# A change to a kernel

A Trainium2 kernel in Tile. Each change is traced through the code before it is run; then its result is given, and at the end why.

## The inputs

From the reference program:

~~~python
D_MODEL = 2048
BATCH = 1
SEQ = 256
DEPTH = 2
EXPAND = 2
D_INNER = EXPAND * D_MODEL
CONV_K = 4
EPS = 1e-6
LRU_WIDTH = D_INNER // 2
LRU_BLOCKS = 16
LRU_BLOCK = LRU_WIDTH // LRU_BLOCKS
LRU_C = 8.0
MLSTM_WIDTH = D_INNER - LRU_WIDTH
MLSTM_HEADS = 4
MLSTM_DV = MLSTM_WIDTH // MLSTM_HEADS
MLSTM_DQK = MLSTM_DV // 2
MLSTM_CHUNK = 64
MLSTM_GATE_IN = MLSTM_HEADS * (2 * MLSTM_DQK + MLSTM_DV)
EVEN_IN = LRU_WIDTH + MLSTM_WIDTH + D_INNER
SSD_HEADDIM = 64
SSD_HEADS = D_INNER // SSD_HEADDIM
SSD_GROUPS = 8
SSD_HPG = SSD_HEADS // SSD_GROUPS
SSD_STATE = 128
SSD_CHUNK = 128
SSD_CONV_DIM = D_INNER + 2 * SSD_GROUPS * SSD_STATE
SSD_IN = D_INNER + SSD_CONV_DIM + SSD_HEADS
N_EVEN = (DEPTH + 1) // 2
N_ODD = DEPTH // 2
HEAD_DIM = 128
ATTN_WIDTH = D_MODEL // 2
N_Q_HEADS = ATTN_WIDTH // HEAD_DIM
N_KV_HEADS = max(1, N_Q_HEADS // 4)
GQA_GROUP = N_Q_HEADS // N_KV_HEADS
KV_WIDTH = N_KV_HEADS * HEAD_DIM
WINDOW = 128
BLOCK = 128
GMLP_HEAD_DIM = 128
CHUNK = 128
def setup_inputs(seed=0):
    out = dict(first_inputs(seed))
    for name, value in second_inputs(seed + 1).items():
        if name != "x":
            out[name + "_2"] = value
    return out
def setup_inputs(seed=0):
    import zlib
    import numpy as np
    out = dict(_drawn_inputs(seed))
    spreads = {}
    factors = {'e_lru_ba': 8.0,
     'e_lru_bx': 8.0,
     'e_conv_m_b': 6.547,
     'e_m_norm': 3.795,
     'norm1_g_2': 3.575,
     'q_norm_g_2': 8.0,
     'k_norm_g_2': 8.0,
     'sink_2': 8.0,
     'sgu_ln_g_2': 8.0,
     'sgu_ln_b_2': 8.0,
     'b_s_2': 7.673,
     'attn_out_g_2': 5.511,
     'sgu_out_g_2': 6.337,
     'norm2_g_2': 5.491,
     'conv_b_2': 8.0}
    for name, (base, spread) in spreads.items():
        noise = np.random.default_rng([zlib.crc32(name.encode()), seed]).standard_normal(out[name].shape)
        drawn = base * np.exp(spread * noise) if base else spread * noise
        out[name] = __import__('jax').numpy.asarray(drawn.astype(out[name].dtype))
    for name, factor in factors.items():
        out[name] = (out[name] * factor).astype(out[name].dtype)
    return out
~~~

## The kernel

This version passes the check below. Parts that the changes do not touch are left out, as marked.

~~~python
from contextlib import ExitStack
import numpy as np
import concourse.bass as bass
import concourse.tile as tile
from concourse import mybir
from concourse._compat import with_exitstack
from concourse.masks import make_identity
F32 = mybir.dt.float32
F32R = mybir.dt.float32r
AF = mybir.ActivationFunctionType
ALU = mybir.AluOpType
AX = mybir.AxisListType
# ... lines 13 to 17 left out
_WIDTHS = [
    ("e_norm", 16), ("cmw", 64), ("cmb", 16), ("wif", 256), ("bif", 8), ("clw", 64), ("clb", 16),
    ("lba", 16), ("lbx", 16), ("lam", 16), ("mnorm", 16), ("o_norm", 16), ("cw", 192), ("cb", 48),
# ... lines 21 to 27 left out
COL = {}
# ... lines 29 to 33 left out
FIRST = COL["wif"][0]
# ... lines 35 to 37 left out
def tile_kernel(ctx: ExitStack, tc: tile.TileContext, d: dict, out, stop_after=None):
    nc = tc.nc
    V, A, G, PE = nc.vector, nc.scalar, nc.gpsimd, nc.tensor
# ... lines 41 to 44 left out
    g2p = ctx.enter_context(tc.tile_pool(name="g2p", bufs=26))
    smp = ctx.enter_context(tc.tile_pool(name="smp", bufs=2))
    psm = ctx.enter_context(tc.tile_pool(name="psm", bufs=2, space=bass.MemoryType.PSUM))
    psa = ctx.enter_context(tc.tile_pool(name="psa", bufs=4, space=bass.MemoryType.PSUM))
# ... lines 49 to 55 stand in the diff
    ones = const.tile([128, 256], F32, name="ones")
    V.memset(ones, 1.0)
    mhalf = const.tile([128, 8], F32, name="mhalf")
    V.memset(mhalf, -0.5)
    def col(name, i, n=1):
        o, w = COL[name]
        return pc[:, o + i : o + i + n]
    def kt(name, dtype=F32R):
        return ktp.tile([128, 4, 2, 256], dtype, tag="kt", name=name)
    def g2(shape, name, dtype=F32):
        return g2p.tile(shape, dtype, tag="g2", name=name)
# ... lines 67 to 69 left out
        return psa.tile(shape, F32, tag="aux", name=name)
    def main_ps():
        return psm.tile([128, 2, 512], F32, tag="mm", name="mm")
    def hi_lo(hi, lo, src):
# ... lines 74 to 88 stand in the diff
        for j in range(0, nk, per):
            h = hlp.tile([128, 1024], F32R, tag="h", name="h")
            l = hlp.tile([128, 1024], F32R, tag="l", name="l")
            hi_lo(h, l, raw[:, j * n : (j + per) * n])
            for i in range(per):
                yield h[:, i * n : i * n + n], l[:, i * n : i * n + n]
    def fm_stream(w, b, c0, nc_):
        for a in range(0, nc_, 2):
# ... lines 97 to 104 left out
            tick()
    def tm_stream(w, b, nu):
        for u in range(nu):
            raw = rawp.tile([128, 2048], F32, tag="raw", name="raw")
            nc.sync.dma_start(out=raw, in_=w[b, u])
            for j, (h, l) in enumerate(split(raw, 4, 512)):
# ... lines 111 to 117 stand in the diff
        for k, h, l in ks:
            x = part(xt, k)
            for f in range(2):
                fs = slice(f * 128, f * 128 + 128)
                PE.matmul(ps[:, f], h[:, fs], x.rearrange("p a t -> p (a t)"), start=(k == 0),
                          stop=False, skip_group_check=True)
                PE.matmul(ps[:, f, 0:256], l[:, fs], x[:, 0], start=False, stop=(k == nk - 1),
                          skip_group_check=True)
        return ps
    def fm_block(w, b, xt, c0=0, nc_=4):
        return fm_mul(fm_stream(w, b, c0, nc_), 4 * nc_, xt)
    def tm_mul(ks, nk, xt):
        ps = main_ps()
        for k, h, l in ks:
            x = part(xt, k)
            for n, (xi, w) in enumerate(((0, h), (0, l), (1, h))):
                for t in range(2):
                    PE.matmul(ps[:, t], x[:, xi, t * 128 : t * 128 + 128], w,
                              start=(k == 0 and n == 0), stop=(k == nk - 1 and n == 2))
        return ps
    def tm_block(w, b, xt, nu=4):
        return tm_mul(tm_stream(w, b, nu), 4 * nu, xt)
    def rsqrt_of(dst, src, scale):
        n = src.shape[-1]
        G.tensor_scalar(dst, src, scale, EPS, ALU.mult, ALU.add)
        G.tensor_tensor(out=dst, in0=dst, in1=mhalf[:, :n], op=ALU.pow)
    def square_sum(src, acc):
        junk = g2(list(src.shape), "junk")
        A.activation(out=junk, in_=src, func=AF.Square, accum_out=acc)
# ... lines 147 to 153 stand in the diff
                V.tensor_scalar(diag[:, t * 128 : t * 128 + 128], ident, self.r[:, t : t + 1], None,
                                ALU.mult)
            yield
            p = aux([128, 256], "rbp")
            PE.matmul(p, ones[:, 0:128], diag, start=True, stop=True)
# ... lines 159 to 175 stand in the diff
            if i:
                G.tensor_tensor(out=acc, in0=acc, in1=sq, op=ALU.add)
        def block(self, i):
            x = xres[:, 2 * i : 2 * i + 2]
            if self.final:
                self.squares(x, self.acc1, i)
                for f in range(2):
                    V.tensor_scalar(x[:, f], x[:, f], col(self.final, 2 * i + f), None, ALU.mult)
            self.squares(x, self.acc, i)
            if i % 2 == 0:
                self.xt[i // 2] = kt(f"xt{i // 2}")
            for f in range(2):
                g = col(self.gain, 2 * i + f)
                hi, lo = (self.xt[i // 2][:, 2 * (i % 2) + f, a] for a in range(2))
# ... lines 190 to 199 stand in the diff
                p = aux([128, 2], "nsp")
                for t in range(2):
                    for f in range(2):
                        PE.matmul(p[:, t : t + 1], acc[:, f, t * 128 : t * 128 + 128], ones[:, 0:1],
# ... lines 204 to 209 left out
            if self.final:
                ss1 = sums(self.acc1, "nsum1")
                rsqrt_of(s1.r, ss1, 1.0 / DM)
                G.tensor_tensor(out=ss, in0=ss, in1=s1.r, op=ALU.mult)
                G.tensor_tensor(out=ss, in0=ss, in1=s1.r, op=ALU.mult)
                rsqrt_of(s.r, ss, 1.0 / DM)
                G.tensor_tensor(out=s.r, in0=s.r, in1=s1.r, op=ALU.mult)
                yield from s.spread()
                yield from s1.spread()
                for i in range(4):
                    yield
                    x = xres[:, 4 * i : 4 * i + 4]
                    V.tensor_tensor(out=x, in0=x, in1=s1.wide(4), op=ALU.mult)
            else:
                rsqrt_of(s.r, ss, 1.0 / DM)
                yield from s.spread()
    def add_block(ps, i):
        x = xres[:, 2 * i : 2 * i + 2]
        for a in range(2):
            V.tensor_tensor(out=x, in0=x, in1=ps[:, :, a * 256 : a * 256 + 256], op=ALU.add)
    def project(w, xt, c0, nc_, after=None):
        for i in range(8):
            add_block(fm_block(w, i, xt, c0, nc_), i)
            if after is not None:
# ... lines 234 to 249 left out
    def evac(dst, ps, s):
        A.activation(out=dst, in_=ps[:, :, 256:512], func=AF.Copy)
        V.tensor_tensor(out=dst, in0=ps[:, :, 0:256], in1=dst, op=ALU.add)
        V.tensor_tensor(out=dst, in0=dst, in1=s.wide(2), op=ALU.mult)
    def causal_in(ps, s, name):
        u = g2([128, 2, 259], name)
        G.memset(u[:, :, 0:3], 0.0)
        evac(u[:, :, 3:259], ps, s)
        return u
    def causal_conv(u, wname, bname, f0, nf, name):
        o = g2([128, 2, 256], name)
        for f in range(2):
            w = lambda tap: col(wname, tap * nf + f0 + f)
            A.activation(out=o[:, f], in_=u[:, f, 3:259], func=AF.Identity,
                         scale=w(3), bias=col(bname, f0 + f))
            for tap in range(3):
                V.scalar_tensor_tensor(
                    out=o[:, f], in0=u[:, f, tap : tap + 256], scalar=w(tap), in1=o[:, f],
                    op0=ALU.mult, op1=ALU.add,
                )
        return o
    def log1p_exp(out, x, np_):
        e = g2([128, 256], "l1pe")[:np_, : x.shape[-1]]
        w = g2([128, 256], "l1pw")[:np_, : x.shape[-1]]
        A.activation(out=e, in_=x, func=AF.Exp)
        V.tensor_scalar(w, e, 1.0, None, ALU.add)
        A.activation(out=out, in_=w, func=AF.Ln)
        V.scalar_tensor_tensor(out=e, in0=w, scalar=-1.0, in1=e, op0=ALU.add, op1=ALU.subtract)
        V.reciprocal(w, w)
        V.tensor_tensor(out=e, in0=e, in1=w, op=ALU.mult)
        V.tensor_tensor(out=out, in0=out, in1=e, op=ALU.subtract)
    def layer_even(xt, s, nxt):
        w_f, w_t, w_out = d["e_in_f"], d["e_in_t"], d["e_w_out"]
        wif = pc[:, COL["wif"][0] : COL["wif"][0] + 256].rearrange("p (c g) -> p c g", g=8)
# ... lines 284 to 290 stand in the diff
            if i == 0:
                xms.append(kt(f"xmhl{j}"))
                xcs.append(kt(f"xmchl{j}"))
            xm, xc = xms[j], xcs[j]
            u = causal_in(ps, s, f"xm{j}")
# ... lines 296 to 299 left out
        def head_qk(j, i):
            dst, scale = ((qs, 1.0), (ks, 1.0 / 16.0))[i]
            ps = fm_block(d["e_qk"], 2 * j + i, [xcs[j]], 0, 1)
            o = g2([128, 2, 256], f"qk{i}{j}")
            A.activation(out=o, in_=ps[:, :, 256:512], func=AF.Copy, scale=scale)
            V.scalar_tensor_tensor(out=o, in0=ps[:, :, 0:256], scalar=scale, in1=o,
# ... lines 306 to 312 stand in the diff
                    "p (h t c) -> p h t c", h=2, t=2))
            pv = tm_block(d["e_vo"], 2 * j, [xms[j]], 1)
            for t in range(2):
                A.activation(out=vs[-1][:, j % 2, t], in_=pv[:, t], func=AF.Copy)
            po = tm_block(d["e_vo"], 2 * j + 1, [xms[j]], 1)
            o = [g2([128, 512], f"og{j}") for _ in range(2)]
            for t in range(2):
                A.activation(out=o[t], in_=po[:, t], func=AF.Sigmoid)
            og.append(o)
        def head_gates(j):
            v = vs[j // 2][:, j % 2]
            vt = [None, None]
            for q in range(2):
                yield
                vt[q] = g2([128, 2, 256], f"vt{j}")
                p = aux([128, 2, 256], "vtp")
                for f in range(2):
                    for t in range(2):
                        PE.transpose(
                            p[:, f, t * 128 : t * 128 + 128],
                            v[:, t, (2 * q + f) * 128 : (2 * q + f + 1) * 128], ident,
                        )
                V.tensor_copy(out=vt[q], in_=p)
            yield
            pg = aux([128, 2, 8], "pg")
            chunks = [(qs[j][:, 0], 2 * j), (qs[j][:, 1], 2 * j + 1), (ks[j][:, 0], 8 + 2 * j),
                      (ks[j][:, 1], 9 + 2 * j)]
            chunks += [(vt[f // 2][:, f % 2], 16 + 4 * j + f) for f in range(4)]
            for t in range(2):
                for n, (a, c_) in enumerate(chunks):
                    PE.matmul(pg[:, t], a[:, t * 128 : t * 128 + 128], wif[:, c_],
                              start=(n == 0 and t == 0), stop=(n == 7), skip_group_check=True)
            V.tensor_tensor(out=gsum, in0=gsum, in1=pg, op=ALU.add)
        hs = sm([128, 2, 4], "mhs", bufs=1)
        def core():
# ... lines 348 to 350 left out
            for i in range(2):
                for t in range(2):
                    PE.transpose(pr[0:4, i, t * 128 : t * 128 + 128], gsum[:, t, 4 * i : 4 * i + 4],
# ... lines 354 to 359 left out
            log1p_exp(gc, tmp, 4)
# ... lines 361 to 363 left out
            V.tensor_tensor_scan(out=gc, data0=on, data1=tmp, initial=0.0, op0=ALU.mult, op1=ALU.add)
            V.tensor_tensor(out=av, in0=ig, in1=gc, op=ALU.subtract)
            V.tensor_tensor_scan(out=mx, data0=on, data1=av, initial=0.0, op0=ALU.mult, op1=ALU.max)
            V.tensor_tensor(out=tmp, in0=gc, in1=mx, op=ALU.add)
# ... lines 368 to 371 left out
            for _ in range(4):
# ... lines 373 to 382 left out
            def weigh(h):
                q, k = qs[h], ks[h]
                pm = aux([128, 256], "pmb")
                PE.matmul(pm, sel[:, h], mx, start=True, stop=True)
                w = g2([128, 384], "mw")
                V.tensor_scalar(w[:, 0:256], pm, cols[:, 0, 0, h : h + 1], 0.0, ALU.subtract, ALU.max)
                V.tensor_scalar(w[:, 256:384], pm[:, 128:256], cols[:, 0, 1, h : h + 1], 0.0,
                                ALU.subtract, ALU.max)
                A.activation(out=w, in_=w, func=AF.Exp, scale=-1.0)
                for c0 in (0, 256):
                    G.affine_select(out=w[:, c0 : c0 + 128], in_=w[:, c0 : c0 + 128],
                                    pattern=[[1, 128]], compare_op=ALU.is_ge, fill=0.0, base=0,
                                    channel_multiplier=-1)
                sc = aux([128, 384], "msc")
                for c in range(2):
                    PE.matmul(sc[:, 0:256], k[:, c, 0:128], q[:, c], start=(c == 0), stop=(c == 1),
                              skip_group_check=True)
                for c in range(2):
                    PE.matmul(sc[:, 256:384], k[:, c, 128:256], q[:, c, 128:256], start=False,
                              stop=(c == 1), skip_group_check=True)
                V.tensor_tensor(out=w, in0=sc, in1=w, op=ALU.mult)
                return w
            def attend(h, w):
                v = vs[h // 2][:, h % 2]
                pd = aux([128, 2], "pd")
                for i, c0 in ((0, 0), (1, 128), (1, 256)):
                    PE.matmul(pd[:, i : i + 1], w[:, c0 : c0 + 128], ones[:, 0:1], start=(c0 == 0),
                              stop=(c0 != 128), skip_group_check=True)
                en = cols[:, 1, :, h]
                V.scalar_tensor_tensor(out=den[:, :, h], in0=pd, scalar=-1.0, in1=en,
                                       op0=ALU.mult, op1=ALU.max)
                V.tensor_tensor(out=den[:, :, h], in0=pd, in1=den[:, :, h], op=ALU.max)
                for t in range(2):
                    pn = aux([128, 512], "pnum")
                    if t == 0:
                        PE.matmul(pn, w[:, 0:128], v[:, 0], start=True, stop=True)
                    else:
                        PE.matmul(pn, w[:, 128:256], v[:, 0], start=True, stop=False)
                        PE.matmul(pn, w[:, 256:384], v[:, 1], start=False, stop=True)
                    square_sum(pn, msq[:, t, h : h + 1])
                    V.tensor_tensor(out=og[h][t], in0=pn, in1=og[h][t], op=ALU.mult)
            w = weigh(0)
            for h in range(4):
                yield
                nxt_w = weigh(h + 1) if h < 3 else None
                attend(h, w)
# ... lines 429 to 431 left out
            G.tensor_tensor(out=hs, in0=den, in1=den, op=ALU.mult)
            G.tensor_tensor(out=hs, in0=hs, in1=msq, op=ALU.mult)
            hf, df = (x.rearrange("p t h -> p (t h)") for x in (hs, den))
            rsqrt_of(hf, hf, 1.0 / 512.0)
            G.tensor_tensor(out=hf, in0=hf, in1=df, op=ALU.mult)
        c8 = sm([128, 16], "c8", bufs=1)
        t8 = sm([128, 16], "t8", bufs=1)
        lam = col("lam", 0, 16)
        V.scalar_tensor_tensor(out=t8, in0=lam, scalar=-1.0, in1=lam, op0=ALU.mult, op1=ALU.min)
        log1p_exp(c8, t8, 128)
        V.tensor_scalar(t8, lam, -1.0, 0.0, ALU.mult, ALU.max)
        V.tensor_tensor(out=c8, in0=c8, in1=t8, op=ALU.add)
        V.tensor_scalar(c8, c8, 8.0, None, ALU.mult)
        yl = [None] * 4
        def lru_x(b):
            wg = g2([128, 2, 2, 128], "wg")
            nc.sync.dma_start(out=wg, in_=d["lru_w"][b])
# ... lines 449 to 455 stand in the diff
                gx = g2([128, 2, 256], "gx")
                for i, (g_, bn) in enumerate(((ga, "lba"), (gx, "lbx"))):
                    p = aux([128, 2, 256], "pgate")
                    for f in range(2):
                        PE.matmul(p[:, f], wg[:, i, f], xc[:, f], start=True, stop=True)
                    for f in range(2):
                        A.activation(out=g_[:, f], in_=p[:, f], func=AF.Sigmoid,
                                     bias=col(bn, 2 * b + f))
                for f in range(2):
                    V.tensor_scalar(ga[:, f], ga[:, f], c8[:, 2 * b + f : 2 * b + f + 1], None, ALU.mult)
# ... lines 466 to 471 left out
                V.scalar_tensor_tensor(out=th, in0=sq, scalar=1.0, in1=th, op0=ALU.add, op1=ALU.mult)
                A.activation(out=th, in_=th, func=AF.Sqrt)
                V.tensor_tensor(out=gx, in0=gx, in1=th, op=ALU.mult)
# ... lines 475 to 488 stand in the diff
            y = yl[b // 2][:, 2 * (b % 2) : 2 * (b % 2) + 2]
            hi_lo(y[:, :, 0], y[:, :, 1], zz)
        for i, ps in enumerate([head_in(0, i) for i in range(2)]):
            head_x(0, i, ps)
        for j in range(4):
            head_vo(j)
            for i in range(2 if j < 3 else 0):
                head_x(j + 1, i, head_in(j + 1, i))
                head_qk(j, i)
        prev = lru_x(0)
        head_qk(3, 0)
# ... lines 500 to 518 stand in the diff
                z = g2([128, 512], "zm")
                A.activation(out=z, in_=pz[:, t], func=AF.Silu, scale=s.of(t))
# ... lines 521 to 527 stand in the diff
        w_f, w_t, w_out = d["o_in_f"], d["o_in_t"], d["o_w_out"]
        bcs = []
        def state_in(b, ps=None):
            u = causal_in(ps or fm_block(w_f, 16 + b, xt), s, f"bc{b}")
            o = causal_conv(u, "cw", "cb", 32 + 2 * b, 48, f"bcc{b}")
            A.activation(out=o, in_=o, func=AF.Silu)
            bcs.append(o)
        first = [fm_block(w_f, 16 + b, xt) for b in range(2)]
        for b in range(2):
            state_in(b, first[b])
# ... lines 538 to 540 left out
        for j in range(2):
# ... lines 542 to 545 left out
            for k in range(8):
                kk = 8 * j + k
                x = part(xt, kk)
                hk, lk = (w[:, k].rearrange("p a b -> p (a b)") for w in (h, l))
                PE.matmul(pdt, hk, x.rearrange("p a t -> p (a t)"), start=(kk == 0), stop=False,
                          skip_group_check=True)
                PE.matmul(pdt[:, 0:256], lk, x[:, 0], start=False, stop=(kk == 15),
                          skip_group_check=True)
        dtt, csb = g2([128, 2, 256], "dtt"), g2([128, 256], "csb")
# ... lines 555 to 561 stand in the diff
        log1p_exp(cs, tmp, 128)
        V.scalar_tensor_tensor(out=dt, in0=dt, scalar=0.0, in1=cs, op0=ALU.max, op1=ALU.add)
        ea = sm([128, 1], "ea", bufs=1)
        A.activation(out=ea, in_=col("alog", 0), func=AF.Exp)
        V.tensor_scalar(tmp, dt, ea, -1.0, ALU.mult, ALU.mult)
        for c in range(2):
            sl = slice(c * 128, c * 128 + 128)
            V.tensor_tensor_scan(out=cs[:, sl], data0=ones[:, sl], data1=tmp[:, sl], initial=0.0,
                                 op0=ALU.mult, op1=ALU.add)
        csx = sm([128, 256], "csx", dtype=F32R, bufs=1)
        A.activation(out=csx, in_=cs, func=AF.Copy)
        V.tensor_tensor(out=csx[64:128], in0=cs[64:128], in1=csx[64:128].bitcast(F32), op=ALU.subtract)
        idd = sm([128, 64], "idd", dtype=F32R, bufs=1)
        V.tensor_tensor(out=idd, in0=ident[:, 0:64], in1=ident[:, 64:128], op=ALU.add)
# ... lines 576 to 580 left out
        def columns():
            for _ in range(5):
                yield
            pt = aux([128, 6, 64], "pdtt")
# ... lines 585 to 591 stand in the diff
            res = []
            for i in range(2):
                u = causal_in(fm_block(w_f, 2 * g + i, xt), s, f"xs{g}")
                xs = causal_conv(u, "cw", "cb", 4 * g + 2 * i, 48, f"xsc{g}")
                A.activation(out=xs, in_=xs, func=AF.Silu)
                res.append(xs)
# ... lines 598 to 609 stand in the diff
                    PE.transpose(p[:, f * 128 : f * 128 + 128],
                                 xs[f // 2][:, f % 2, t * 128 : t * 128 + 128], ident)
                V.tensor_tensor(out=e8(xdt[t]), in0=e8(p), in1=bc(dtT[:, t, hs_], 64), op=ALU.mult)
                V.tensor_tensor(out=e8(yy[t]), in0=e8(p), in1=bc(col("dskip", 8 * g, 8), 64),
# ... lines 614 to 624 left out
            for i in range(4):
                if i % 2 == 0:
                    yield
                dq = g2([128, 2, 2, 128], f"dd{g}_{i}")
# ... lines 629 to 647 left out
                dd.append(dq)
            yield
            for t in range(2):
# ... lines 651 to 654 left out
                              skip_group_check=True)
                V.tensor_tensor(out=yy[t], in0=yy[t], in1=p, op=ALU.add)
            p = aux([128, 512], "pyo")
# ... lines 658 to 696 stand in the diff
        project(w_out, ys[2], 6, 2, nxt.block)
    def rope_tables_for(g_row, cs_t, name):
        gb = sm([128, 128], "gb", bufs=1)
# ... lines 700 to 708 left out
    def head_norm_rope(src, nh, tables, t, r, r2, scale):
        cg, sg = tables
        n = nh * 128
        raw = g2([128, 512], "hraw")[:, :n]
        A.activation(out=raw, in_=src, func=AF.Copy)
        sq = g2([128, 512], "hsq")[:, :n]
        G.tensor_tensor(out=sq, in0=raw, in1=raw, op=ALU.mult)
        ms = sm([128, 4], "hms")[:, :nh]
        h3 = lambda a: a.rearrange("p (h c) -> p h c", h=nh)
        V.tensor_reduce(out=ms, in_=h3(sq), axis=AX.X, op=ALU.add)
        G.tensor_scalar(ms, ms, r2[:, t : t + 1], EPS, ALU.mult, ALU.add)
        G.tensor_tensor(out=ms, in0=ms, in1=mhalf[:, :nh], op=ALU.pow)
        G.tensor_scalar(ms, ms, r[:, t : t + 1], scale, ALU.mult, ALU.mult)
        V.tensor_tensor(out=h3(raw), in0=h3(raw), in1=bc(ms, 128), op=ALU.mult)
        for a, b in ((0, 64), (64, 0)):
            G.tensor_tensor(out=h3(sq)[:, :, a : a + 64], in0=h3(raw)[:, :, b : b + 64],
                            in1=sg[:, t, a : a + 64].unsqueeze(1).to_broadcast([128, nh, 64]),
                            op=ALU.mult)
        V.tensor_tensor(out=h3(raw), in0=h3(raw),
                        in1=cg[:, t].unsqueeze(1).to_broadcast([128, nh, 128]), op=ALU.mult)
        V.tensor_tensor(out=raw, in0=raw, in1=sq, op=ALU.add)
        return raw
# ... lines 731 to 735 left out
    def layer_mix(l, xt, s, nxt):
        w_in, w_o = d[f"w_in_{l}"], d[f"w_o_{l}"]
        L = f"_{l}"
# ... lines 739 to 741 left out
        tq = rope_tables_for(d["q_norm_g"][l], cs_t, "rq")
        lngb = [[g2([128, 512], f"ln{n}{i}") for i in range(2)] for n in "gb"]
        for n, tiles in zip("gb", lngb):
            for i in range(2):
                nc.sync.dma_start(
                    out=tiles[i],
                    in_=d[f"sgu_ln_{n}"][l, i * 512 : i * 512 + 512].partition_broadcast(128))
        wsT = [g2([128, 4, 128], f"wsT{q}") for q in range(2)]
        def spatial_weights():
            for q in range(2):
                wraw = g2([128, 4, 128], "wsraw")
                nc.sync.dma_start(out=wraw, in_=d["w_s"][l, :, 4 * q : 4 * q + 4])
                yield
                p = aux([128, 4, 128], "wsp")
# ... lines 756 to 762 stand in the diff
        at = at.rearrange("p a b c -> p (a b c)").rearrange("p (h t c) -> p h t c", h=2, t=2)
        ssa = sm([128, 2, 2], "ssa")
        def turn_k(raws):
            yield
            yield
# ... lines 768 to 775 stand in the diff
                for i in range(4):
                    PE.transpose(p[:, i], raws[t][:, i * 128 : i * 128 + 128], ident)
                for i in range(2):
# ... lines 779 to 786 stand in the diff
                sc = []
                for i in range(2):
                    z = g2([128, 2, 256], "s")
                    p = aux([128, 2, 256], "sp")
                    for e in range(2):
                        PE.matmul(p[:, e], qT[i][:, e, t * 128 : t * 128 + 128], kT[:, hk],
# ... lines 793 to 803 left out
                    sc.append(z)
# ... lines 805 to 808 left out
                for e in range(4):
                    z = sc[e // 2][:, e % 2]
                    A.activation(out=z, in_=z, func=AF.Exp, bias=m[:, e : e + 1],
# ... lines 812 to 819 stand in the diff
                    for e in range(4):
# ... lines 821 to 827 stand in the diff
                        PE.matmul(po[:, e], pT[kc][:, e], vv[:, kc, hk * 128 : hk * 128 + 128],
                                  start=(e == 0 and kc == 0), stop=(kc == 1), skip_group_check=True)
# ... lines 830 to 840 stand in the diff
            for hk in range(2):
# ... lines 842 to 860 stand in the diff
        raws = []
# ... lines 862 to 872 stand in the diff
            ps = tm_block(w_in, 5 + i, xt)
            for t in range(2):
                A.activation(out=vn[:, t, i * 512 : i * 512 + 512], in_=ps[:, t],
# ... lines 876 to 878 left out
        V.tensor_reduce(out=mu, in_=sv, axis=AX.X, op=ALU.add)
# ... lines 880 to 886 left out
        V.tensor_reduce(out=rv, in_=sv2, axis=AX.X, op=ALU.add)
        rsqrt_of(rv, rv, 1.0 / 1024.0)
        for t in range(2):
            for i in range(2):
                f = vn[:, t, i * 512 : i * 512 + 512]
# ... lines 892 to 898 stand in the diff
            for t in range(2):
                yield
                for q in range(2):
                    p = aux([128, 4, 128], "fp")
                    for h in range(4):
                        hh = 4 * q + h
                        PE.matmul(p[:, h], wsT[q][:, h], vn[:, t, hh * 128 : hh * 128 + 128],
                                  start=(h == 0), stop=True, skip_group_check=True)
# ... lines 907 to 914 stand in the diff
            zs = []
            for t in range(2):
# ... lines 917 to 923 stand in the diff
                square_sum(f, ssg[:, t, i : i + 1])
        rs = sm([128, 2], "rs")
        V.tensor_reduce(out=rs, in_=ssg, axis=AX.X, op=ALU.add)
        rsqrt_of(rs, rs, 1.0 / 1024.0)
        def sgu_out(i):
            for t in range(2):
# ... lines 930 to 942 stand in the diff
        w_up, w_down = d[f"w_up_{l}"], d[f"w_down_{l}"]
        L = f"_{l}"
        hts = []
        def half(b, ps):
            u = g2([128, 2, 258], "fu")
            G.memset(u[:, :, 0::257], 0.0)
            evac(u[:, :, 1:257], ps, s)
            o = g2([128, 2, 256], "fo")
            for f in range(2):
                w = lambda tap: col("fw" + L, tap * 88 + 2 * b + f)
                A.activation(out=o[:, f], in_=u[:, f, 1:257], func=AF.Identity,
                             scale=w(1), bias=col("fb" + L, 2 * b + f))
                for tap in (0, 2):
                    V.scalar_tensor_tensor(
                        out=o[:, f], in0=u[:, f, tap : tap + 256], scalar=w(tap), in1=o[:, f],
                        op0=ALU.mult, op1=ALU.add,
                    )
            return o
        def pair(b):
# ... lines 962 to 970 left out
            hts.append(h)
# ... lines 972 to 983 left out
    def store(i):
        nc.sync.dma_start(out=out[:, 2 * i : 2 * i + 2], in_=xres[:, 2 * i : 2 * i + 2])
    def done(stage):
        if stop_after != stage:
            return False
        drain()
        for i in range(8):
# ... lines 991 to 1019 stand in the diff
    k, n = w.shape
    return np.ascontiguousarray(
        w.reshape(k // 512, 4, 128, n // 256, 256).transpose(3, 0, 2, 1, 4)
# ... lines 1023 to 1028 left out
def pack(a):
# ... lines 1030 to 1036 left out
    for name, key in (
        ("e_norm", "e_norm"), ("clb", "e_conv_l_b"), ("lba", "e_lru_ba"), ("lbx", "e_lru_bx"),
        ("lam", "e_lru_lam"), ("cmb", "e_conv_m_b"), ("o_norm", "o_norm"), ("cb", "o_conv_b"),
# ... lines 1040 to 1049 left out
    put("bif", np.broadcast_to(a["e_b_if"], (128, 8)))
# ... lines 1051 to 1068 left out
def host_arrays(inputs):
    a = {k: np.asarray(v) for k, v in inputs.items()}
    res = {
        "pc": pack(a),
# ... lines 1073 to 1110 left out
def kernel(**inputs):
    from concourse.bass_utils import run_bass_kernel_spmd
# ... lines 1113 to 1116 left out
~~~

## The check

Each version is built for the chip and then run in the instruction-level simulator with its race detector on. The run must end, and the outputs must be finite and agree with the reference within bounds. A version can fail by a data race, a semaphore race, a deadlock, NaN or inf, wrong values, a read of memory that it has not written, or a refusal by the build. The simulator fills memory that was never written with NaN and refuses most reads of bytes that still belong to an earlier tile. Tile gives a tile its slot at its first write; tiles of one tag take their slots in the order in which the code first writes them, while other ready work may be reordered; a deadlock over slots is found when the kernel is built.

## Change 1, to the kernel above

~~~diff
--- before.py
+++ after.py
@@ -49,7 +49,7 @@
     pc = const.tile([128, NCOL], F32, name="pc")
     nc.sync.dma_start(out=pc[:, :FIRST], in_=d["pc"][:, :FIRST])
     xres = const.tile([128, 16, S], F32, name="xres")
-    for i in range(4):
+    def load_x(i):
         nc.sync.dma_start(out=xres[:, 4 * i : 4 * i + 4], in_=d["xT"][:, 4 * i : 4 * i + 4])
     ident = const.tile([128, 128], F32, name="ident")
     make_identity(nc, ident)
@@ -74,15 +74,30 @@
         A.activation(out=hi, in_=src, func=AF.Copy)
         V.tensor_tensor(out=lo, in0=src, in1=hi.bitcast(F32), op=ALU.subtract)
     tasks = []
+    class Task:
+        def __init__(self, steps):
+            self.steps, self.over = steps, False
+            tasks.append(self)
+        def step(self):
+            if not self.over and next(self.steps, tasks) is tasks:
+                self.over = True
+                tasks.remove(self)
+        def finish(self):
+            while not self.over:
+                self.step()
+    class Parts:
+        def __init__(self, n):
+            self.tiles, self.tasks = [None] * n, [None] * n
+        def make(self, i, steps):
+            self.tasks[i] = Task(self.run(i, steps))
+        def run(self, i, steps):
+            yield from steps
+            assert self.tiles[i] is not None
     def tick():
         for g in list(tasks):
-            if next(g, tasks) is tasks:
-                tasks.remove(g)
+            g.step()
     def drain():
         while tasks:
-            tick()
-    def ensure(ready):
-        while not ready():
             tick()
     def split(raw, nk, n):
         per = 1024 // n
@@ -111,7 +126,14 @@
                 yield 4 * u + j, h, l
             tick()
     def part(xt, k):
-        ensure(lambda: xt[k // 4] is not None)
+        if isinstance(xt, Norm):
+            while xt.n <= k:
+                xt.task.step()
+            xt = xt.xt
+        elif isinstance(xt, Parts):
+            if xt.tiles[k // 4] is None:
+                xt.tasks[k // 4].finish()
+            xt = xt.tiles
         return xt[k // 4][:, k % 4]
     def fm_mul(ks, nk, xt):
         ps = main_ps()
@@ -147,7 +169,10 @@
     class Scale:
         def __init__(self, name):
             self.r, self.rb = sm([128, 2], name + "r"), sm([128, 256], name + "rb")
-            self.ready = False
+            self.ready, self.task = False, None
+        def ensure(self):
+            while not self.ready:
+                self.task.step()
         def spread(self):
             diag = g2([128, 256], "diag")
             for t in range(2):
@@ -159,17 +184,17 @@
             V.tensor_copy(out=self.rb, in_=p)
             self.ready = True
         def wide(self, n):
-            ensure(lambda: self.ready)
+            self.ensure()
             return self.rb.unsqueeze(1).to_broadcast([128, n, 256])
         def of(self, t):
-            ensure(lambda: self.ready)
+            self.ensure()
             return self.r[:, t : t + 1]
     class Norm:
         def __init__(self, gain, final=None):
             self.gain, self.final = gain, final
             self.acc = g2([128, 2, 256], "nacc")
             self.acc1 = g2([128, 2, 256], "nacc1") if final else None
-            self.xt = [None] * 4
+            self.xt, self.n, self.task = [None] * 4, 0, None
         def squares(self, x, acc, i):
             sq = g2([128, 2, 256], "nsq") if i else acc
             A.activation(out=sq, in_=x, func=AF.Square)
@@ -190,10 +215,16 @@
                 A.activation(out=hi, in_=x[:, f], func=AF.Copy, scale=g)
                 V.scalar_tensor_tensor(out=lo, in0=x[:, f], scalar=g, in1=hi.bitcast(F32),
                                        op0=ALU.mult, op1=ALU.subtract)
-        def finish(self):
+            self.n = 2 * i + 2
+        def finish(self, before=()):
             s = Scale("n")
             s1 = Scale("f") if self.final else None
-            tasks.append(self.steps(s, s1))
+            def run():
+                yield from before
+                yield from self.steps(s, s1)
+            self.task = s.task = Task(run())
+            if s1:
+                s1.task = s.task
             return s
         def steps(self, s, s1):
             def sums(acc, name):
@@ -284,7 +315,7 @@
         gsum = sm([128, 2, 8], "gsum", bufs=1)
         for t in range(2):
             V.tensor_copy(out=gsum[:, t], in_=col("bif", 0, 8))
-        qs, ks, og, vs, xms, xcs = [], [], [], [], [], []
+        qs, ks, og, vs, xms, xcs, gates = [], [], [], [], [], [], []
         def head_in(j, i):
             return fm_block(w_f, 8 + 2 * j + i, xt)
         def head_x(j, i, ps):
@@ -306,7 +337,7 @@
                                    op0=ALU.mult, op1=ALU.add)
             dst.append(o)
             if i:
-                tasks.append(head_gates(j))
+                gates.append(Task(head_gates(j)))
         def head_vo(j):
             if j % 2 == 0:
                 vs.append(kt(f"v{j}", F32).rearrange("p a b c -> p (a b c)").rearrange(
@@ -449,7 +480,6 @@
             u = causal_in(fm_block(w_f, b, xt), s, f"xl{b}")
             xc = causal_conv(u, "clw", "clb", 2 * b, 16, f"xlc{b}")
             hh = g2([128, 2, 256], f"lh{b}")
-            over = []
             def steps():
                 yield
                 ga = g2([128, 2, 256], "ga")
@@ -475,14 +505,12 @@
                 for f in range(2):
                     V.tensor_tensor_scan(out=hh[:, f], data0=ga[:, f], data1=gx[:, f],
                                          initial=0.0, op0=ALU.mult, op1=ALU.add)
-                over.append(True)
-            tasks.append(steps())
-            return hh, over
-        def lru_z(b, hh, over):
+            return hh, Task(steps())
+        def lru_z(b, hh, task):
             zz = g2([128, 2, 256], f"zl{b}")
             evac(zz, fm_block(w_f, 16 + b, xt), s)
             A.activation(out=zz, in_=zz, func=AF.Silu)
-            ensure(lambda: over)
+            task.finish()
             V.tensor_tensor(out=zz, in0=zz, in1=hh, op=ALU.mult)
             if b % 2 == 0:
                 yl[b // 2] = kt(f"yl{b}")
@@ -500,19 +528,20 @@
         head_qk(3, 1)
         for b in range(8):
             if b == 1:
-                drain()
-                tasks.append(core())
+                for g in gates:
+                    g.finish()
+                core_task = Task(core())
             cur = lru_x(b + 1) if b < 7 else None
             lru_z(b, *prev)
             prev = cur
-        drain()
-        ym = [None] * 4
+        core_task.finish()
+        ym = Parts(4)
         def mix_m(j):
             yield
             y = kt(f"ym{j}")
             yield from to_feature(y, lambda t, f: og[j][t][:, f * 128 : f * 128 + 128],
                                   lambda f: col("mnorm", 4 * j + f))
-            ym[j] = y
+            ym.tiles[j] = y
         for j in range(4):
             pz = tm_block(w_t, j, xt)
             for t in range(2):
@@ -521,7 +550,7 @@
                 V.scalar_tensor_tensor(out=og[j][t], in0=og[j][t], scalar=hs[:, t, j : j + 1],
                                        in1=z, op0=ALU.mult, op1=ALU.mult)
         for i in range(4):
-            tasks.append(mix_m(i))
+            ym.make(i, mix_m(i))
         project(w_out, yl, 0, 4)
         project(w_out, ym, 4, 4, nxt.block)
     def layer_odd(xt, s, nxt):
@@ -555,7 +584,7 @@
         dt, tmp, cs = dtt[:, 0], dtt[:, 1], csb
         A.activation(out=dt, in_=pdt[:, 256:512], func=AF.Copy)
         V.tensor_tensor(out=dt, in0=pdt[:, 0:256], in1=dt, op=ALU.add)
-        ensure(lambda: s.ready)
+        s.ensure()
         V.tensor_tensor(out=dt, in0=dt, in1=s.rb, op=ALU.mult)
         V.tensor_scalar(dt, dt, col("dtb", 0), None, ALU.add)
         V.scalar_tensor_tensor(out=tmp, in0=dt, scalar=-1.0, in1=dt, op0=ALU.mult, op1=ALU.min)
@@ -585,7 +614,7 @@
             for i, (a, c) in enumerate(((dt, 0), (dt, 1), (cs, 0), (cs, 1), (tmp, 0), (tmp, 1))):
                 PE.transpose(pt[:, i], a[0:64, c * 128 : c * 128 + 128], ident[0:64, 0:64])
             V.tensor_copy(out=tt, in_=pt)
-        tasks.append(columns())
+        columns_task = Task(columns())
         for b in range(2, 8):
             state_in(b)
         def group_x(g):
@@ -598,12 +627,12 @@
             xss.append(res)
         def e8(a):
             return a.rearrange("p (e c) -> p e c", e=8)
-        def scan_steps(g, done):
+        def scan_steps(g, yy):
             hs_ = slice(8 * g, 8 * g + 8)
             xs = xss[g]
             yield
             xdt = [g2([128, 512], f"xdt{g}") for _ in range(2)]
-            yy = [g2([128, 512], f"yy{g}") for _ in range(2)]
+            yy += [g2([128, 512], f"yy{g}") for _ in range(2)]
             for t in range(2):
                 p = aux([128, 512], "xstp")
                 for f in range(4):
@@ -658,39 +687,39 @@
             PE.matmul(p, cb[:, 1], xdec, start=True, stop=True)
             V.tensor_tensor(out=e8(xdec), in0=e8(p), in1=bc(ecT[:, hs_], 64), op=ALU.mult)
             V.tensor_tensor(out=yy[1], in0=yy[1], in1=xdec, op=ALU.add)
-            done.append(yy)
-        def group_z(g, done):
+        def group_z(g, yy, task):
             pz = tm_block(w_t, g, xt)
             z = [g2([128, 512], f"z{g}") for _ in range(2)]
             ss = sm([128, 2], "gss")
             rg = sm([128, 2], "grg")
             for t in range(2):
                 A.activation(out=z[t], in_=pz[:, t], func=AF.Silu, scale=s.of(t))
-            ensure(lambda: done)
-            yy = done[0]
+            task.finish()
             for t in range(2):
                 V.tensor_tensor(out=yy[t], in0=yy[t], in1=z[t], op=ALU.mult)
                 square_sum(yy[t], ss[:, t : t + 1])
                 rsqrt_of(rg[:, t : t + 1], ss[:, t : t + 1], 1.0 / 512.0)
                 A.activation(out=yy[t], in_=yy[t], func=AF.Copy, scale=rg[:, t : t + 1])
-            tasks.append(turn_y(g, yy))
+            place, at = where[g]
+            ys[place].make(at, turn_y(g, yy))
         def turn_y(g, yy):
             yield
             y = kt(f"y{g}")
             yield from to_feature(y, lambda t, f: yy[t][:, f * 128 : f * 128 + 128],
                                   lambda f: col("gnorm", 4 * g + f))
             place, at = where[g]
-            ys[place][at] = y
+            ys[place].tiles[at] = y
         xss = []
-        ys = [[None] * 4, [None] * 2, [None] * 2]
+        ys = [Parts(4), Parts(2), Parts(2)]
         where = [(0, i) for i in range(4)] + [(1, 0), (1, 1), (2, 0), (2, 1)]
         group_x(0)
+        columns_task.finish()
         for g in range(8):
-            done = []
-            tasks.append(scan_steps(g, done))
+            yy = []
+            task = Task(scan_steps(g, yy))
             if g < 7:
                 group_x(g + 1)
-            group_z(g, done)
+            group_z(g, yy, task)
             if g == 4:
                 project(w_out, ys[0], 0, 4)
         project(w_out, ys[1], 4, 2)
@@ -756,7 +785,7 @@
                 for h in range(4):
                     PE.transpose(p[:, h], wraw[:, h], ident)
                 A.activation(out=wsT[q], in_=p, func=AF.Copy)
-        mix = [[None] * 2, [None] * 2]
+        mix = [Parts(2), Parts(2)]
         kT = g2([128, 2, 256], "kT")
         vv = g2([128, 2, 256], "vv")
         at = kt("at", F32)
@@ -768,8 +797,8 @@
             for t in range(2):
                 turn_heads(kT[:, :, t * 128 : t * 128 + 128], raws[t], 2)
         def attend(hk, raws):
-            for _ in range(3):
-                yield
+            yield
+            yield
             qT = [g2([128, 2, 256], f"qT{hk}") for _ in range(2)]
             for t in range(2):
                 p = aux([128, 4, 128], "hp")
@@ -779,8 +808,7 @@
                     A.activation(out=qT[i][:, :, t * 128 : t * 128 + 128], in_=p[:, 2 * i : 2 * i + 2],
                                  func=AF.Copy)
             sk = col("sink" + L, 4 * hk, 4)
-            for t in range(2):
-                yield
+            def weigh(t):
                 m = sm([128, 4], "am")
                 dn = sm([128, 4], "adn")
                 ek = sm([128, 4], "aek")
@@ -812,8 +840,8 @@
                                  accum_out=dn[:, e : e + 1])
                 V.tensor_tensor(out=dn, in0=dn, in1=ek, op=ALU.add)
                 V.reciprocal(dn, dn)
-                yield
-                yield
+                return sc, dn
+            def turned(sc):
                 pT = []
                 for kc in range(2):
                     p = aux([128, 4, 128], "ptp")
@@ -821,7 +849,8 @@
                         PE.transpose(p[:, e], sc[e // 2][:, e % 2, kc * 128 : kc * 128 + 128], ident)
                     pT.append(g2([128, 4, 128], "pT"))
                     V.tensor_copy(out=pT[kc], in_=p)
-                yield
+                return pT
+            def values(t, pT, dn):
                 po = aux([128, 4, 128], "po")
                 for e in range(4):
                     for kc in range(2):
@@ -830,11 +859,18 @@
                 V.tensor_tensor(out=at[:, hk, t].rearrange("p (h c) -> p h c", h=4), in0=po,
                                 in1=bc(dn, 128), op=ALU.mult)
                 square_sum(at[:, hk, t], ssa[:, t, hk : hk + 1])
-        def attention():
-            for hk in range(2):
-                while qraws[hk] is None:
+            for t in range(2):
+                yield
+                sc, dn = weigh(t)
+                yield
+                yield
+                pT = turned(sc)
+                yield
+                values(t, pT, dn)
+        def attention_out(tasks2):
+            for task in tasks2:
+                while not task.over:
                     yield
-                yield from attend(hk, qraws[hk])
             ra = sm([128, 2], "ra")
             V.tensor_reduce(out=ra, in_=ssa, axis=AX.X, op=ALU.add)
             rsqrt_of(ra, ra, 1.0 / 1024.0)
@@ -842,19 +878,17 @@
                 for t in range(2):
                     A.activation(out=at[:, hk, t], in_=at[:, hk, t], func=AF.Copy,
                                  scale=ra[:, t : t + 1])
-            yield
             for hk in range(2):
+                yield
                 m = kt(f"mix{hk}")
                 yield from to_feature(m, lambda t, f: at[:, hk, t, f * 128 : f * 128 + 128],
                                       lambda f: col("aog" + L, 4 * hk + f))
-                mix[0][hk] = m
-                yield
-        qraws = [None, None]
-        tasks.append(spatial_weights())
+                mix[0].tiles[hk] = m
+        Task(spatial_weights())
         ps = tm_block(w_in, 2, xt)
         ps_q = tm_block(w_in, 0, xt)
         r = s.r
-        ensure(lambda: s.ready)
+        s.ensure()
         r2 = sm([128, 2], "r2")
         G.tensor_tensor(out=r2, in0=r, in1=r, op=ALU.mult)
         G.tensor_scalar(r2, r2, 1.0 / 128.0, None, ALU.mult)
@@ -862,11 +896,13 @@
         for t in range(2):
             A.activation(out=vv[:, t], in_=ps[:, t, 256:512], func=AF.Copy, scale=r[:, t : t + 1])
             raws.append(head_norm_rope(ps[:, t, 0:256], 2, tk, t, r, r2, 1.0))
-        tasks.append(turn_k(raws))
-        tasks.append(attention())
+        Task(turn_k(raws))
+        heads = []
         for hk in range(2):
             ps = tm_block(w_in, 1, xt) if hk else ps_q
-            qraws[hk] = [head_norm_rope(ps[:, t], 4, tq, t, r, r2, 128.0 ** -0.5) for t in range(2)]
+            heads.append(Task(attend(hk, [head_norm_rope(ps[:, t], 4, tq, t, r, r2, 128.0 ** -0.5)
+                                          for t in range(2)])))
+        out_task = Task(attention_out(heads))
         vn = kt("vn", F32).rearrange("p a b c -> p (a b c)").rearrange("p (t c) -> p t c", t=2)
         sv = sm([128, 2, 2], "sv")
         for i in range(2):
@@ -892,7 +928,6 @@
                 V.scalar_tensor_tensor(out=f, in0=f, scalar=rv[:, t : t + 1], in1=lngb[0][i],
                                        op0=ALU.mult, op1=ALU.mult)
                 V.tensor_tensor(out=f, in0=f, in1=lngb[1][i], op=ALU.add)
-        gated = []
         def gate():
             yield
             yield
@@ -907,8 +942,7 @@
                     V.tensor_tensor(
                         out=vn[:, t, q * 512 : q * 512 + 512].rearrange("p (h c) -> p h c", h=4),
                         in0=p, in1=bc(col("bs" + L, 4 * q, 4), 128), op=ALU.add)
-            gated.append(True)
-        tasks.append(gate())
+        gate_task = Task(gate())
         ssg = sm([128, 2, 2], "ssg")
         for i in range(2):
             ps = tm_block(w_in, 3 + i, xt)
@@ -917,7 +951,7 @@
                 z = g2([128, 512], "gu")
                 A.activation(out=z, in_=ps[:, t], func=AF.Gelu_apprx_tanh, scale=r[:, t : t + 1])
                 zs.append(z)
-            ensure(lambda: gated)
+            gate_task.finish()
             for t in range(2):
                 f = vn[:, t, i * 512 : i * 512 + 512]
                 V.tensor_tensor(out=f, in0=f, in1=zs[t], op=ALU.mult)
@@ -930,13 +964,14 @@
                 f = vn[:, t, i * 512 : i * 512 + 512]
                 A.activation(out=f, in_=f, func=AF.Copy, scale=rs[:, t : t + 1])
             yield
-            yield
             m = kt(f"mix{2 + i}")
             yield from to_feature(m, lambda t, f: vn[:, t, (4 * i + f) * 128 : (4 * i + f + 1) * 128],
                                   lambda f: col("sog" + L, 4 * i + f))
-            mix[1][i] = m
+            mix[1].tiles[i] = m
         for i in range(2):
-            tasks.append(sgu_out(i))
+            mix[1].make(i, sgu_out(i))
+        for task in heads + [out_task]:
+            task.finish()
         project(w_o, mix[0], 0, 2)
         project(w_o, mix[1], 2, 2, nxt.block)
     def layer_ffn(l, xt, s, after):
@@ -991,29 +1026,33 @@
             store(i)
         return True
     n0 = Norm("e_norm")
-    for i in range(8):
-        n0.block(i)
-        if i == 3:
-            nc.sync.dma_start(out=pc[:, FIRST:], in_=d["pc"][:, FIRST:])
-    s = n0.finish()
+    def first():
+        for i in range(8):
+            if i % 2 == 0:
+                load_x(i // 2)
+            if i == 6:
+                nc.sync.dma_start(out=pc[:, FIRST:], in_=d["pc"][:, FIRST:])
+            n0.block(i)
+            yield
+    s = n0.finish(first())
     n1 = Norm("o_norm")
-    layer_even(n0.xt, s, n1)
+    layer_even(n0, s, n1)
     if done(0):
         return
     s = n1.finish()
     cur = Norm("n1_0", "fg")
-    layer_odd(n1.xt, s, cur)
+    layer_odd(n1, s, cur)
     if done(1):
         return
     for l in range(2):
         s = cur.finish()
         na = Norm(f"n2_{l}")
-        layer_mix(l, cur.xt, s, na)
+        layer_mix(l, cur, s, na)
         if done(2 + 2 * l):
             return
         s = na.finish()
         cur = Norm("n1_1") if l == 0 else None
-        layer_ffn(l, na.xt, s, cur.block if cur else store)
+        layer_ffn(l, na, s, cur.block if cur else store)
         if l == 0 and done(3):
             return
 def fm(w):
~~~

### Trace

1. Hunks in order.
   - `load_x(i)` replaces the immediate loop of four loads into `xres`.
   - `Task` and `Parts` replace bare generators and `ensure`.
   - `part` steps a `Norm` task or finishes a `Parts` task.
   - `Scale` gets `task` and `ensure`.
   - `Norm` gets `n`, and `finish(before)` runs a preamble.
   - Even layer: `gates`, `core_task`, `Parts(4)` for `ym`, and `lru_z` takes a task.
   - Odd layer: `columns_task`, `yy` filled in place, `ys` as `Parts`.
   - Mix layer: `attend` split into `weigh`, `turned`, `values`; two head tasks plus `attention_out`; one yield fewer in `sgu_out`; `gate_task`; explicit finishes before `project`.
   - Top level: `first()` now holds the `xres` loads, the load of `pc[:, FIRST:]` and `n0.block`. Layers receive the `Norm` itself.

2. `Task` mechanics. `Task.__init__` only stores the generator and appends it to `tasks`; nothing runs. `step` calls `next(self.steps, tasks)`; exhaustion returns `tasks`, sets `over` and removes the entry. `tick` iterates over `list(tasks)`, so an entry finished meanwhile is met with `over` true and skipped. Does any generator step itself while running? `steps` calls `s1.wide(4)` only after `yield from s1.spread()`, which sets `self.ready = True`, so `ensure` does not loop. That closes re-entry there.

3. `part` on `n0`. In the first matmul block k = 0 and `n` = 0, so one step runs: `load_x(0)`, `n0.block(0)`, `n` = 2. At k = 2 the second step runs block 1 and `n` = 4. At k = 14 block 7 gives `n` = 16 unless ticks came earlier. `xt.xt[k // 4]` is created at even i, so k = 4 needs block 2, which `n <= k` forces. Each `load_x(i // 2)` covers `xres` columns 4·(i//2) to +4, and block i reads 2i to 2i+2: i = 1 reads 2..3 of load 0, i = 7 reads 14..15 of load 3. The `xres` accesses close.

4. The `pc` table. Two DMAs write it. The first, `out=pc[:, :FIRST]`, is still issued at once. The second, `nc.sync.dma_start(out=pc[:, FIRST:], in_=d["pc"][:, FIRST:])`, moved inside `first()` under `if i == 6`. Which reads of columns at or above `FIRST` come earlier in the code? `FIRST = COL["wif"][0]`, and `_WIDTHS` lists `e_norm` 16, `cmw` 64, `cmb` 16, `wif` 256, `bif` 8. The loop filling `COL` is left out; laid out in list order, `wif` starts at 96 and `bif` occupies 352..360. Blocks of `n0` read `e_norm`, columns 0..16, which is covered.

5. Start of `layer_even`. The call order is `s = n0.finish(first())`, `n1 = Norm("o_norm")`, `layer_even(n0, s, n1)`. `finish` builds two `Scale` objects at most and a `Task`; no step. Inside `layer_even`, `wif` is only a view. Then `V.tensor_copy(out=gsum[:, t], in_=col("bif", 0, 8))` is emitted for t = 0 and 1. Does a step occur before it? Steps come from `tick`, `part`, `finish` of a task or `ensure`; the lines between function entry and this copy contain none of them. So at this point `first()` has made zero trips and the second `pc` DMA does not exist yet. Columns 352..360 have no writer before this read.

6. Could Tile order the later DMA before the copy? Dependencies follow the traced accesses: the copy comes first and the DMA second, so the pair is a write after a read. The DMA is held behind the copy, on every schedule. In the old code the eight `n0.block` calls and this DMA were emitted before `layer_even`, which made it a read after a write. The order is reversed.

7. A second instance. `lam = col("lam", 0, 16)` is read by `V.scalar_tensor_tensor(out=t8, in0=lam, ...)` in the body of `layer_even`, above `for i, ps in enumerate([head_in(0, i) ...])`. That `head_in` is the first consumer of a stream, hence the first step. `lam` lies after `wif` in `_WIDTHS`, so this reads unwritten bytes too. The values flow on: `gsum` feeds `G`-gate sums through `V.tensor_tensor(out=gsum, in0=gsum, in1=pg, op=ALU.add)`, and no later line rewrites `gsum` from the loaded table. (The add is on the Vector engine, not GpSimd.)

8. Remaining even layer. `cmw` and `cmb`, used by `head_x`, are below `FIRST`. `wif` is read by `head_gates` tasks, created after both `head_in(0, ·)` blocks have forced `n` = 16, so the DMA is traced by then. `gates` holds four tasks, all finished at b = 1 before `Task(core())`. `core_task.finish()` precedes the use of `hs`. `lru_z` finishes its own scan task before reading `hh`. `ym` tiles are set by `ym.tiles[j] = y` before the assertion in `Parts.run`. These close.

9. Odd layer. `yy` is an empty list passed to both functions; `yy += [...]` extends it in place, and `group_z` indexes it after `task.finish()`. Group 4 is `(1, 0)`, made before `project(w_out, ys[0], 0, 4)`, which needs groups 0 to 3, already made. `columns_task.finish()` stands before the first `scan_steps` task, so `tt` is written first. These close.

10. Mix layer. `mix[0].tasks` stays `[None, None]`; would `part` call `None.finish()`? `out_task.finish()` is reached before `project(w_o, mix[0], 0, 2)`. Inside it, `attention_out` loops on `while not task.over`, and the heads are finished first by the list order, so both tiles are set and the branch is not taken. `turn_k` has two leading yields and is registered before the heads; it writes `kT` in the tick where a head first writes `qT`, and `weigh` follows one yield later. Both heads may now hold `qT`, `sc` and `pT` together from the 26 `g2` slots. The total cannot be formed, since the rope tables' lines are left out; no cycle is visible in the printed lines.

11. Weighing. The reads of `bif` and `lam` precede their only writer in the traced order, on every schedule. The simulator's memory there was never written, so the `gsum` copy consumes NaN fill; the cause and first event is the unwritten read, with NaN as its consequence. A slot deadlock in the mix layer would be met earlier, at build, but nothing printed establishes one. The forecast is a read of memory never written, at the `gsum` initialisation or the `lam` chain.

Verdict before the run: it reads memory that it has not written, or goes out of bounds (chance of passing: 4 in 100).

### Result

The version read memory that it had not written, or went out of bounds.

~~~text
RuntimeError: Attempt to read data for sbuf tensor pc_79 (id: 6) accessed memory that's uninitialized
~~~

## Trying a fix

Steps 4 to 7 found this. The message's `pc_79` is the table `pc`; the `bif` and `lam` reads precede the DMA under `if i == 6`. That write must be traced before `layer_even`, so issuing it before `first()` cures both reads.

~~~diff
--- before.py
+++ after.py
@@ -1027,10 +1027,9 @@
         return True
     n0 = Norm("e_norm")
+    nc.sync.dma_start(out=pc[:, FIRST:], in_=d["pc"][:, FIRST:])
     def first():
         for i in range(8):
             if i % 2 == 0:
                 load_x(i // 2)
-            if i == 6:
-                nc.sync.dma_start(out=pc[:, FIRST:], in_=d["pc"][:, FIRST:])
             n0.block(i)
             yield
~~~

Both parts of `pc` now have their writers traced before `layer_even` reads `bif` or `lam`, so Tile makes those reads wait. The four `load_x` calls and eight norm blocks stay deferred, and no tile is added. The remaining risks are a fault in the simulator that the first hid, and slot pressure in the mix layer, whose two head tasks may overlap. The build had already finished with the same tiles, which makes a slot deadlock unlikely. Chance of passing: 88 in 100.

The patched version passed the check.

The run confirms that issuing the load before the layer cures the refused read, with `lam` covered as well; the patched version was not run on a chip. The cause's "That write must be traced before `layer_even`" is too strict: the write need only precede the first read inside it. No order is added between engines beyond those reads waiting for their data. Given up is the load's deferred place: it is now issued ahead of the four `load_x` calls.

## Why change 1 failed

The deciding rule: the simulator refuses a Vector engine read of bytes never written, and Tile by itself makes a read wait only for a writer traced before it. In the earlier passing kernel, the eight `n0.block` calls and this DMA were traced before `layer_even`, which protected both reads. On a chip the failing version would copy `gsum` and compute `c8` from whatever bytes `pc` held before the load, so results would be harmed (not run).

The trace in hindsight. The forecast was right. Steps 5 and 6 decided it, and step 7 added `lam`, a real second instance. The message names the table and not the read, so it does not tell which of the two was refused first.

The sums hold: 16 + 64 + 16 = 96 for `wif`, and 96 + 256 = 352 for `bif`.

False step: step 11, "the `gsum` copy consumes NaN fill". The simulator refused an uninitialized read of the table, so no NaN was consumed.

Step 4's column positions assumed list order in the left-out `COL` loop, and step 8's remark on `cmw` and `cmb` rested on left-out lines of `head_x`. Step 10 left slot pressure in `g2` open; the patch does not touch it, and the patched version passed, so the doubt is settled for the build.

To carry over. When a load moves from straight-line code into a generator that runs only when stepped, find the first step and check that every read of the loaded region, small constants set up at the top of a layer included, is emitted after the trip that issues the load.
